# A change to a kernel

A Trainium2 kernel in Tile. Each change is traced through the code before it is run; then its result is given, and at the end why.

## The inputs

From the reference program:

~~~python
D_MODEL = 1024
BATCH = 1
SEQ = 512
DEPTH = 1
ATT_GROUPS = ((128, 1), (512, 4), (2048, 16))
ATT_HEADS_PER_GROUP = 4
ATT_HEADS = ATT_HEADS_PER_GROUP * len(ATT_GROUPS)
ATT_HEAD_DIM = 128
ATT_BLOCK = 128
ATT_W = ATT_HEADS * ATT_HEAD_DIM
ATT_OUT_W = ATT_HEADS_PER_GROUP * ATT_HEAD_DIM
RET_HEADS = 4
RET_QK_DIM = D_MODEL // RET_HEADS
RET_V_DIM = 2 * D_MODEL // RET_HEADS
RET_QK_W = RET_HEADS * RET_QK_DIM
RET_V_W = RET_HEADS * RET_V_DIM
RET_CHUNK = 128
D_FF = 4 * D_MODEL
IN_SPLITS = (ATT_W, ATT_W, ATT_W, RET_QK_W, RET_QK_W, RET_V_W, RET_V_W, D_MODEL, D_MODEL)
IN_W = sum(IN_SPLITS)
EPS = 1e-6
DEPTH_2 = 2
N_A_LAYERS = DEPTH_2 // 2
N_B_LAYERS = DEPTH_2 - N_A_LAYERS
EXPAND = 2
CONV_D = EXPAND * D_MODEL
CONV_WIDTH = 3
N_HEADS = 16
HEAD_DIM = D_MODEL // N_HEADS
N_KV_GROUPS = 4
HEADS_PER_GROUP = N_HEADS // N_KV_GROUPS
ATTN_D = N_HEADS * HEAD_DIM
KV_D = N_KV_GROUPS * HEAD_DIM
N_BRANCH = 3
N_KV_STREAMS = 6
ROT_DIM = HEAD_DIM // 4
N_LOCAL = 2
def setup_inputs(seed=0):
    out = dict(first_inputs(seed))
    for name, value in second_inputs(seed + 1).items():
        if name != "x":
            out[name + "_2"] = value
    return out
def setup_inputs(seed=0):
    import zlib
    import numpy as np
    out = dict(_drawn_inputs(seed))
    spreads = {}
    factors = {'norm1_g': 2.975,
     'q_norm_g': 8.0,
     'k_norm_g': 8.0,
     'ret_gn_g': 7.076,
     'ret_gn_b': 7.146,
     'norm2_g': 2.84,
     'a_norm_2': 21.392,
     'kv_norm_2': 64.0,
     'cmp_pos_k_2': 64.0,
     'cmp_w1_k_2': 27.696,
     'cmp_w2_k_2': 28.568,
     'cmp_pos_v_2': 124.109,
     'b_norm_2': 64.0,
     'final_norm_2': 162.093,
     'w_kv_2': 3.305,
     'cmp_w1_v_2': 8.0,
     'cmp_w2_v_2': 6.757,
     'b_w_in_2': 3.22,
     'b_w_out_2': 3.173}
    for name, (base, spread) in spreads.items():
        noise = np.random.default_rng([zlib.crc32(name.encode()), seed]).standard_normal(out[name].shape)
        drawn = base * np.exp(spread * noise) if base else spread * noise
        out[name] = jnp.asarray(drawn.astype(out[name].dtype))
    for name, factor in factors.items():
        out[name] = (out[name] * factor).astype(out[name].dtype)
    return out
~~~

## The kernel

This version passes the check below. Parts that the changes do not touch are left out, as marked.

~~~python
import math
from collections import deque
from contextlib import ExitStack
import numpy as np
import concourse.bass as bass
import concourse.tile as tile
from concourse import mybir
from concourse._compat import with_exitstack
from concourse.masks import make_identity
F32 = mybir.dt.float32
F32R = mybir.dt.float32r
BF16 = mybir.dt.bfloat16
I32 = mybir.dt.int32
AF = mybir.ActivationFunctionType
ALU = mybir.AluOpType
AX = mybir.AxisListType
PSUM = bass.MemoryType.PSUM
DRAM = bass.MemoryType.DRAM
S = 512
D = 1024
NEG = -1e30
EPS = 1e-6
RS = -1.0 / 8192
RATE = (3.2, 1.7, 1.7, 2.0)
import os
VEC = {}
# ... lines 27 to 31 left out
NVEC = sum(v[1] for v in VEC.values())
class Weights:
    def __init__(self, nc, pool, ahead=1, ahead_dma=2):
        self.nc, self.pool = nc, pool
        self.plan, self.raws, self.ready = [], deque(), deque()
        self.n_dma = self.n_split = self.n_out = 0
        self.ahead, self.ahead_dma = ahead, ahead_dma
        self.todo, self.lazy, self.sub = deque(), False, nc.vector
    def raws_in(self, pool, bufs):
        while self.raws:
            self._split()
        self.raw_pool, self.raw_bufs = pool, bufs
    def _dma(self):
# ... lines 45 to 49 left out
        for j in range(0, nk, kt):
            raw = self.raw_pool.tile([128, 1024], F32, tag="raw", name="raw", bufs=self.raw_bufs)
# ... lines 52 to 61 left out
    def _split(self):
# ... lines 63 to 66 left out
        for j, raw in parts:
            wh, wl = (
                self.pool.tile([128, 1024], F32R, tag=t, name=t, bufs=4)[:, :kt * n].rearrange("p (k c) -> p k c", k=kt)
                for t in ("wh", "wl"))
            def part(k, j=j, raw=raw, wh=wh, wl=wl):
                if gain is None:
                    nc.scalar.activation(wh[:, k], raw[:, k], AF.Copy)
                    self.sub.tensor_sub(wl[:, k], raw[:, k], wh[:, k].bitcast(F32))
                else:
                    gk = gain[:, j + k:j + k + 1]
                    nc.scalar.activation(wh[:, k], raw[:, k], AF.Copy, scale=gk)
                    nc.vector.scalar_tensor_tensor(
                        wl[:, k], raw[:, k], gk, wh[:, k].bitcast(F32), op0=ALU.mult, op1=ALU.subtract)
# ... lines 80 to 88 left out
    def step(self, n=1):
        for _ in range(n):
            if self.todo:
                self.todo.popleft()()
    def get(self):
        self.n_out += 1
        self.step(len(self.todo))
        while self.n_dma < min(self.n_out + self.ahead_dma, len(self.plan)):
            self._dma()
        while self.n_split < min(self.n_out + self.ahead, len(self.plan)):
            self._split()
        return self.ready.popleft()
@with_exitstack
def block_kernel(ctx, tc, I, out):
    nc = tc.nc
    V, A, G, PE = nc.vector, nc.scalar, nc.gpsimd, nc.tensor
    P = 128
    cp = ctx.enter_context(tc.tile_pool(name="cp", bufs=1))
    wp = ctx.enter_context(tc.tile_pool(name="wp", bufs=4))
    st = ctx.enter_context(tc.tile_pool(name="st", bufs=4))
    dr = ctx.enter_context(tc.tile_pool(name="dr", bufs=1, space=DRAM))
    psg = ctx.enter_context(tc.tile_pool(name="psg", bufs=4, space=PSUM))
    psa = ctx.enter_context(tc.tile_pool(name="psa", bufs=1, space=PSUM))
    xin = I["x"][0].rearrange("(t p) d -> p t d", p=P)
    vec = cp.tile([P, NVEC], F32, name="vec")
    A.dma_start(out=vec, in_=I["vecs"])
    ident = cp.tile([P, P], F32, name="ident")
    make_identity(nc, ident)
    def vcol(name, a=None, b=None):
        o, n = VEC[name]
        return vec[:, o + (a or 0):o + (n if b is None else b)]
    ws = Weights(nc, wp)
    bg = deque()
    def tick(n=1):
        for _ in range(n):
            while bg:
                try:
                    next(bg[0])
                    break
                except StopIteration:
                    bg.popleft()
    def finish(gen):
        while gen in bg:
            tick()
    def rsqrt(dst, src, n, by=V):
        a = st.tile([P, 24], F32, tag="rs_a", name="rs_a")[:, :n]
# ... lines 135 to 149 left out
    def split_T(dst_h, dst_l, t, src, gain=None):
        for b in range(2):
            ps = psa.tile([P, 4, P], F32, tag="tr", name="tr", bufs=2)
# ... lines 153 to 159 left out
            else:
                y = rp.tile([P, 4, P], F32, tag="gx", name="gx", bufs=2)
# ... lines 162 to 165 left out
    def norm(src, xs, scale=None, by=V):
        v = st.tile([P, 1], F32, tag="msq", name="msq")
        A.activation(xs, src, AF.Square, scale=1.0 if scale is None else scale, accum_out=v)
        V.tensor_scalar(v, v, 1.0 / D, EPS, op0=ALU.mult, op1=ALU.add)
        r = st.tile([P, 1], F32, tag="rstd", name="rstd")
        rsqrt(r, v, 1, by)
        if scale is not None:
            by.tensor_tensor(r, r, scale, op=ALU.mult)
        V.tensor_scalar(xs, src, r, RS, op0=ALU.mult, op1=ALU.mult)
    late = []
    def arrive(t, xs, gain=None):
        x = cur["x"]
        if t < 2:
            late.append(lambda: split_T(*x, t, xs, gain))
        else:
            split_T(*x, t, xs, gain)
    def mm3(ps, lh, ll, rh, rl, start, stop, check=True):
        PE.matmul(ps, lh, rh, start=start, stop=False, skip_group_check=not check)
        PE.matmul(ps, lh, rl, start=False, stop=False, skip_group_check=not check)
        PE.matmul(ps, ll, rh, start=False, stop=stop, skip_group_check=not check)
    def gemm7(op, evac):
        banks = {}
        for name, o, at_ in (("p1", "a11", "g0"), ("p7", "s3", "g1"), ("p4", "a22", "g1"), ("p5", "s1", "os"),
# ... lines 189 to 191 left out
            if new:
                banks[at_] = [psa.tile([P, 512], F32, tag=at_[i], name="g") if at_ == "os" else
                              psg.tile([P, 512], F32, tag="g", name="g") for i in range(2)]
# ... lines 195 to 201 left out
    def st_unit(w, k0, c0, sums):
        d = {f"w{a + 1}{b + 1}": (w, k0 + 512 * a, 4, [(c0 + 512 * b, 512)], None) for a in range(2) for b in range(2)}
        d.update({n: (sums[n], 0, 4, [(0, 512)], None) for n in sums})
        return [d[n] for n in ("w11", "t3", "t4", "t1", "t2", "w21", "w22")]
    def st_sums(w, k0, c0):
        q = {(a, b): w[k0 + 512 * a:k0 + 512 * a + 512, c0 + 512 * b:c0 + 512 * b + 512]
             for a in range(2) for b in range(2)}
        t = {n: dr.tile([512, 512], F32, name=f"{n}_{len(st_names)}") for n in ("t1", "t2", "t3", "t4")}
        st_names.append(0)
        def put(n, src):
            return lambda: G.dma_start(out=t[n], in_=src)
        def add(n, src):
            return lambda: G.dma_start(out=t[n], in_=src, accum_op=ALU.add)
        return t, [put("t1", q[0, 0]), put("t3", q[0, 1]), add("t1", q[0, 1]), add("t3", q[1, 1]),
                   put("t2", t["t1"]), add("t2", q[1, 1]), put("t4", t["t2"]), add("t4", q[1, 0])]
    def operands(make, hold, first, h, r0, r1, scratch):
        def put(name, src):
            if h == 0:
                hold[name] = [make(name, x) for x in "hl"]
            hi, lo = (x[:, 2 * h:2 * h + 2] for x in hold[name])
            A.activation(hi, src, AF.Copy)
            V.tensor_sub(lo, src, hi.bitcast(F32))
# ... lines 224 to 239 left out
        put("s4", s2)
    def acc7(u, first, last, done, before=False):
        res = cur["res"]
        lo, hi = slice(0, 512), slice(512, 1024)
        def add(dst, ps, op=ALU.add):
            V.tensor_tensor(dst, dst, ps, op=op)
        def add_u(i, u):
            add(res[:, 2 + i, hi], u, ALU.subtract)
            add(res[:, 2 + i, lo], u)
            add(res[:, i, hi], u, ALU.subtract)
# ... lines 250 to 273 left out
    def gemm(xs_mode, xk, nu, evac, pace=1, halves=None):
        banks = [psg.tile([P, 512], F32, tag="g", name="g") for _ in range(4)]
# ... lines 276 to 298 left out
    def job(units, fn):
        ws.plan.extend(units)
        jobs.append(fn)
    def U(w, k0, nk, cols, gain=None, per=4):
        return [(w, k0 + 128 * u, min(per, nk), cols, None if gain is None else vcol(gain, u, u + min(per, nk)))
                for u in range(0, nk, per)]
    xp = ctx.enter_context(tc.tile_pool(name="xp", bufs=1))
    def new_x():
        return (xp.tile([P, 8, S], F32R, tag="xh", name="xh"), xp.tile([P, 8, S], F32R, tag="xl", name="xl"))
    cur = {}
    def xk(k):
        return cur["x"][0][:, k], cur["x"][1][:, k]
    fa, fr = ExitStack(), ExitStack()
    rp = fr.enter_context(tc.tile_pool(name="rp", bufs=1))
    ws.raws_in(rp, 4)
    pa = fa.enter_context(tc.tile_pool(name="pa", bufs=1))
    def page(tag, bufs, dt=F32, shape=(P, 4, S)):
        return pa.tile(list(shape), dt, tag=tag, name=tag, bufs=bufs)
    w_in = I["w_in"][0]
    gq = cp.tile([P, 12], F32, name="gq")
    rg2 = cp.tile([P, 32], F32, name="rg2")
# ... lines 320 to 334 left out
    vdram = {g: dr.tile([S, 512], F32, name=f"vdram{g}") for g in (1, 2)}
    sdram = dr.tile([S, 16], F32, name="sdram")
    wdram = dr.tile([S, 8], F32, name="wdram")
    st12 = cp.tile([P, 4, 16], F32, name="st12")
    st0 = cp.tile([P, 4, 8], F32, name="st0")
    w12 = cp.tile([P, 4, 8], F32, name="w12")
    w0 = cp.tile([P, 4, 4], F32, name="w0")
    def qk_block(g, which, col):
        def run():
            raw = page("rk", 2)
            ssq = st.tile([P, 16], F32, tag="ssq", name="ssq")
            at[which, g] = (raw, ssq)
            def evac(t, ps):
                A.activation(raw[:, t], ps, AF.Copy)
                sq = pa.tile([P, 4, P], F32, tag="s2", name="sq", bufs=8)
                A.activation(sq, ps.rearrange("p (h d) -> p h d", h=4), AF.Square)
                V.tensor_reduce(ssq[:, 4 * t:4 * t + 4], sq, axis=AX.X, op=ALU.add)
            gemm(True, xk, 2, evac, 2)
        job(U(w_in, 0, 8, [(col + g * 512, 512)]), run)
    def v_block(g):
        def run():
# ... lines 356 to 358 left out
            def evac(t, ps):
                if g == 0:
                    A.activation(vp_[:, t], ps, AF.Copy)
                else:
                    tmp = pa.tile([P, 512], F32, tag="s2", name="vtmp", bufs=8)
                    A.activation(tmp, ps, AF.Copy)
                    G.dma_start(out=vd[t * P:(t + 1) * P, :], in_=tmp)
# ... lines 366 to 370 left out
    def s2(shape, name, dt=F32):
        return pa.tile(shape, dt, tag="s2", name=name, bufs=8)
    def attn(g):
        tab = pa.tile([P, 4, 256], F32, tag="tab", name="tab", bufs=1)
        n = 256 if g == 0 else 128
        nc.sync.dma_start(out=tab[:, :, :n], in_=I[f"c_alibi{g}"])
        T = {}
        for which in "kq":
            raw, ssq = at.pop((which, g))
            r = st.tile([P, 16], F32, tag="rk16", name="rk16")
# ... lines 381 to 387 left out
            for h in range(4):
                ps = psa.tile([P, 4, P], F32, tag="tr", name="tr", bufs=2)
# ... lines 390 to 404 left out
        for r in range(4):
# ... lines 406 to 414 left out
            for h0 in range(0, 4, hp):
                ps = psa.tile([P, hp, nk * P], F32, tag="s", name="s")
# ... lines 417 to 427 left out
            po = psa.tile([P, 512], F32, tag="o", name="o")
            for kb in range(nk):
                ps = psa.tile([P, 4, P], F32, tag="tr", name="tr", bufs=2)
# ... lines 431 to 441 left out
    def merge():
        sn = cp.tile([P, 4, 16], F32, name="sn")
        G.dma_start(out=sn, in_=sdram.rearrange("(t p) s -> p t s", p=P))
        wn = cp.tile([P, 4, 8], F32, name="wn")
        e = cp.tile([P, 3, 4, 4], F32, name="e3")
        f = cp.tile([P, 4, 4, 4], F32, name="f3")
# ... lines 448 to 470 left out
        for i in range(4):
            a = o0[:, i].rearrange("p (h d) -> p h d", h=4)
            V.tensor_tensor(a, a, w0[:, i, :, None].to_broadcast([P, 4, P]), op=ALU.mult)
            ps = psa.tile([P, 4, P], F32, tag="tr", name="tr", bufs=2)
# ... lines 475 to 478 left out
        for r in range(4):
# ... lines 480 to 486 left out
            ps = psa.tile([P, 4, P], F32, tag="tr", name="tr", bufs=2)
# ... lines 488 to 500 left out
    def merge_start():
        at["gen"] = merge()
        bg.append(at["gen"])
    job([], merge_start)
    ya = {}
    def gate_a(cb):
        def run():
            y = page("y", 2)
            ya[cb] = y
            gemm(False, xk, 2, lambda i, ps: A.activation(y[:, i], ps, AF.Tanh, scale=0.5), 2)
        job(U(w_in, 0, 8, [(10752 + cb * 512, 512)]), run)
    def proj_a(cb):
        def run():
            finish(at["gen"])
            oah, oal = at["oa"]
            y = ya[cb]
            gemm(False, lambda k: (oah[:, k], oal[:, k]), 1,
                 lambda i, ps: V.scalar_tensor_tensor(y[:, i], y[:, i], 1.0, ps, op0=ALU.add, op1=ALU.mult))
        job(U(I["w_proj_a"][0], 0, 4, [(cb * 512, 512)]), run)
# ... lines 520 to 526 left out
    def sum_some(n, after):
        if sum_steps:
            tiny = rp.tile([P, 64], F32, tag="tiny", name="tiny", bufs=1)
            guard = G.tensor_copy(tiny[:, 0:1], after[:, 0:1])
            with tc.issue_after(guard.ins):
                for _ in range(min(n, len(sum_steps))):
                    sum_steps.popleft()()
    bacc = rp.tile([P, 8, S], F32, tag="res", name="bacc")
    rt = {}
    def split2(hi, lo, ps):
        A.activation(hi, ps, AF.Copy)
        V.tensor_sub(lo, ps, hi.bitcast(F32))
    def ret_qk(h):
        def run():
            hi, lo = page("rk", 2, F32R), page("rk", 2, F32R)
            rt["qk", h] = (hi, lo)
            gemm(False, xk, 2, lambda i, ps: split2(hi[:, i], lo[:, i], ps))
            sum_some(4, hi[:, 0].bitcast(F32))
        job(U(w_in, 0, 8, [(4608 + h * 256, 256), (5632 + h * 256, 256)]), run)
    def ret_v(h):
        def run():
            hi, lo = page("tk", 2, F32R), page("tk", 2, F32R)
            rt["v", h] = (hi, lo)
            gemm(True, xk, 2, lambda i, ps: split2(hi[:, i], lo[:, i], ps))
            sum_some(4, hi[:, 0].bitcast(F32))
            rt["gen", h] = ret(h)
            bg.append(rt["gen", h])
        job(U(w_in, 0, 8, [(6656 + h * 512, 512)]), run)
    def ret(h):
        qh, ql = rt.pop(("qk", h))
        vh, vl = rt.pop(("v", h))
        dec = pa.tile([P, 4, 256], F32, tag="tab", name="dec", bufs=1).rearrange("p a b -> p (a b)")[:, :512]
# ... lines 559 to 561 left out
        for i in range(4):
            n = S - i * P
            ps = psa.tile([P, 512], F32, tag="s", name="s")[:, :n]
# ... lines 565 to 579 left out
        for t in range(4):
            ps = psa.tile([P, 512], F32, tag="os"[t % 2], name="o")
# ... lines 582 to 584 left out
            bs = st.tile([P, 6], F32, tag="bs", name="bs")
            mv = st.tile([P, 2], F32, tag="mv", name="mv")
            V.bn_stats(bs, ps)
            V.bn_aggr(mv, bs)
            rs = st.tile([P, 1], F32, tag="rs", name="rs")
# ... lines 590 to 603 left out
        for f in range(4):
            ps = psa.tile([P, 4, P], F32, tag="tr", name="tr", bufs=2)
# ... lines 606 to 615 left out
    def ret_g(h):
        def run():
            sg = page("o", 3)
            def evac(i, ps):
                A.activation(sg[:, i], ps, AF.Tanh, scale=0.5)
                V.scalar_tensor_tensor(sg[:, i], sg[:, i], 1.0, ps, op0=ALU.add, op1=ALU.mult)
            gemm(False, xk, 2, evac)
            rt["sg", h] = sg
            sum_some(4, sg[:, 0])
        job(U(w_in, 0, 8, [(8704 + h * 512, 512)]), run)
    def proj_b(h):
        def run(cb):
            finish(rt["gen", h])
            oh, ol = rt["o", h]
            def evac(i, ps):
                dst = bacc[:, 4 * cb + i]
                if h == 0:
                    A.activation(dst, ps, AF.Copy)
                else:
                    V.tensor_tensor(dst, ps, dst, op=ALU.add)
                if h == 3 and cb == 0:
                    blend(0, i, rt["th"][:, i])
            gemm(False, lambda k: (oh[:, k], ol[:, k]), 1, evac)
            rt["pb"] = 2 * h + cb
        for cb in range(2):
            job(U(I["w_proj_b"][0], h * 512, 4, [(cb * 512, 512)]), lambda cb=cb: run(cb))
    for cb in range(2):
        gate_a(cb)
# ... lines 644 to 653 left out
    def gate_b(cb):
        def run():
            if cb == 0:
                th = rt["th"] = page("rk", 2)
                gemm(False, xk, 2, lambda i, ps: A.activation(th[:, i], ps, AF.Tanh, scale=0.5))
                return
            def evac(i, ps):
                t = s2([P, 512], "tb")
                A.activation(t, ps, AF.Tanh, scale=0.5)
                blend(1, i, t)
            gemm(False, xk, 2, evac)
        job(U(w_in, 0, 8, [(11776 + cb * 512, 512)]), run)
    def blend(cb, i, t):
        if i == 0:
            ya["hl", cb] = [page(*(("tk", 2), ("o", 3))[cb], F32R) for _ in range(2)]
        hi, lo = ya["hl", cb]
        V.scalar_tensor_tensor(t, t, 1.0, bacc[:, 4 * cb + i], op0=ALU.add, op1=ALU.mult)
        V.tensor_tensor(t, t, ya[cb][:, i], op=ALU.add)
        A.activation(hi[:, i], t, AF.Copy)
        V.tensor_sub(lo[:, i], t, hi[:, i].bitcast(F32))
# ... lines 674 to 676 left out
    def w_out(cb):
        def run():
            if cb == 0:
                cur["res"] = rp.tile([P, 4, D], F32, tag="res", name="res")
                for t in range(4):
                    nc.scalar.dma_start(out=cur["res"][:, t], in_=xin[:, t])
            def evac(t, ps):
                dst = cur["res"][:, t, cb * 512:(cb + 1) * 512]
                V.scalar_tensor_tensor(dst, ps, 0.5, dst, op0=ALU.mult, op1=ALU.add)
                if cb == 1:
                    if t == 0:
                        cur["x"] = new_x()
                    split_T(*cur["x"], t, cur["res"][:, t], "norm2")
            def yk(k):
                hi, lo = ya["hl", k // 4]
                return hi[:, k % 4], lo[:, k % 4]
            gemm(True, yk, 2, evac)
        job(U(I["w_out"][0], 0, 8, [(cb * 512, 512)]), run)
    for cb in range(2):
# ... lines 696 to 698 left out
    def ffn_start():
        fa.close()
        ff["p"] = fb.enter_context(tc.tile_pool(name="pb", bufs=1))
        ff["u"] = fft("u", (P, 2, 512), "u", 1)
        r2 = ff["r2"] = st.tile([P, 4], F32, tag="r2", name="r2")
        for t in range(4):
            v = st.tile([P, 1], F32, tag="msq", name="msq")
            A.activation(fft("xs", (P, D), "r1", 2), cur["res"][:, t], AF.Square, accum_out=v)
            V.tensor_scalar(v, v, 1.0 / D, EPS, op0=ALU.mult, op1=ALU.add)
            V.reciprocal(r2[:, t:t + 1], v)
            V.tensor_scalar(cur["res"][:, t], cur["res"][:, t], v, None, op0=ALU.mult)
    def fft(name, shape, tag, bufs, dt=F32):
        return ff["p"].tile(list(shape), dt, tag=tag, name=name, bufs=bufs)
    job([], ffn_start)
    def operand_tile(pool, bufs):
        return lambda name, x: pool.tile([P, 4, 256], F32R, tag=name + x, name=name,
                                         bufs=bufs if name in ("a11", "s3") else 1)
    def scratch_tile(pool):
        return lambda: pool.tile([P, 2, 256], F32, tag="sT", name="sT", bufs=3)
    def up(b):
        def run():
# ... lines 720 to 722 left out
            def evac(i, ps):
                if b % 2 and i % 2 == 0:
                    ff["r1"] = fft("r1", (P, 2, S), "r1", 2)
                r = ff["r1"][:, i % 2] if b % 2 else ff["r0"][:, i]
                A.activation(r, ps, AF.Relu)
                A.activation(r, r, AF.Square)
                if i % 2:
                    operands(operand_tile(ff["p"], 2), ff[b // 2], b % 2 == 0, i // 2, ff["r0"][:, i - 1:i + 1],
                             ff.get("r1"), scratch_tile(ff["p"]))
            gemm(False, xk, 2, evac, halves="first" if b == 0 else None)
        job(U(I["w_up"][0], 0, 8, [(b * 512, 512)]), run)
    def down(q):
        def run():
            def done(t):
                if t == 2:
                    cur["x"] = new_x()
                if t == 2:
                    ff["xs"] = fft("xs", (P, 2, D), "r0", 1)
                xs = ff["xs"][:, t - 2] if t > 1 else fft("xs", (P, D), "r1", 2)
                norm(cur["res"][:, t], xs, ff["r2"][:, t:t + 1], G)
                arrive(t, xs, "anorm")
                V.tensor_scalar(cur["res"][:, t], cur["res"][:, t], ff["r2"][:, t:t + 1], None, op0=ALU.mult)
            gemm7(lambda name: ff[q][name], acc7(ff["u"], q == 0, q == 3, done, q == 2))
        job(st_unit(I["w_down"][0], q * 1024, 0, sums["down", q]), run)
    up(0), up(1)
# ... lines 748 to 755 left out
    hdram = dr.tile([S, D], F32, name="hdram")
    def conv_start():
        fb.close()
        cv["p"] = fc.enter_context(tc.tile_pool(name="pc", bufs=1))
        cv["u"] = cv["p"].tile([P, 2, 512], F32, name="u")
        cv["taps"] = cv["p"].tile([P, 64], F32, name="taps")
        V.tensor_scalar(cv["taps"][:, :48], vcol("conv"), 0.5, None, op0=ALU.mult)
    job([], conv_start)
    a_in, a_out = I["a_w_in_2"][0], I["a_w_out_2"][0]
    def conv_blocks(j):
        def c_run():
            cv["c", j] = cv["p"].tile([P, 4, S], F32, tag="c", name="c", bufs=3)
            gemm(False, xk, 2, lambda i, ps: A.activation(cv["c", j][:, i], ps, AF.Copy),
                 halves="last" if j == 0 else None)
        def u_run():
            c, taps = cv["c", j], cv["taps"]
            def evac(i, ps):
                vp_ = cv["p"].tile([P, S + 64], F32, tag="vp", name="vp", bufs=2)
                G.memset(vp_[:, 0:2], 0.0)
                V.tensor_mul(vp_[:, 2:S + 2], ps, c[:, i])
                o = 4 * j + i
                A.activation(c[:, i], vp_[:, 2:S + 2], AF.Copy, scale=taps[:, o + 32:o + 33])
                V.scalar_tensor_tensor(c[:, i], vp_[:, 1:S + 1], taps[:, o + 16:o + 17], c[:, i],
                                       op0=ALU.mult, op1=ALU.add)
                V.scalar_tensor_tensor(c[:, i], vp_[:, 0:S], taps[:, o:o + 1], c[:, i], op0=ALU.mult, op1=ALU.add)
            gemm(False, xk, 2, evac)
        def z_run():
            c = cv["c", j]
            def evac(i, ps):
                s = cv["p"].tile([P, S], F32, tag="s", name="s", bufs=2)
                A.activation(s, ps, AF.Tanh, scale=0.5)
                V.scalar_tensor_tensor(s, s, 1.0, ps, op0=ALU.add, op1=ALU.mult)
                G.tensor_mul(c[:, i], c[:, i], s)
            gemm(False, xk, 2, evac)
        def b_run():
            c = cv["c", j]
            if j % 2 == 0:
                cv["y", j // 2] = {}
            def evac(i, ps):
                V.tensor_mul(c[:, i], ps, c[:, i])
                if i % 2:
                    r0 = cv["c", j - j % 2][:, i - 1:i + 1]
                    operands(operand_tile(cv["p"], 1), cv["y", j // 2], j % 2 == 0, i // 2, r0, c[:, i - 1:i + 1],
                             scratch_tile(cv["p"]))
            gemm(False, xk, 2, evac)
        for o, fn in ((2048, c_run), (4096, u_run), (6144, z_run), (0, b_run)):
            if o == 0 and j == 2:
                conv_out(0)
            job(U(a_in, 0, 8, [(o + j * 512, 512)]), fn)
    def conv_out(m):
        def run():
            def done(t):
                if t == 2:
                    cur["x"] = new_x()
                if t % 2 == 0:
                    cv["xs"] = cv["p"].tile([P, 2, D], F32, tag="c", name="xs", bufs=3)
                norm(cur["res"][:, t], cv["xs"][:, t % 2], None, G)
                arrive(t, cv["xs"][:, t % 2])
                nc.scalar.dma_start(out=hdram[t * P:(t + 1) * P, :], in_=cur["res"][:, t])
            gemm7(lambda name: cv["y", m][name], acc7(cv["u"], m == 0, m == 1, done, m == 0))
        job(st_unit(a_out, m * 1024, 0, sums["out", m]), run)
    for j in range(4):
# ... lines 818 to 821 left out
    def nsa_start():
# ... lines 823 to 825 left out
        ws.raw_pool = n_["p"] = fd.enter_context(tc.tile_pool(name="pd", bufs=1))
        cm = n_["cmask"] = n_["p"].tile([P, 4, 32], F32, name="cmask")
        rp_ = n_["rope"] = n_["p"].tile([P, 4, 32], F32, name="rope")
        mk = n_["mask"] = n_["p"].tile([P, P], BF16, name="mask")
        ib = n_["ib"] = n_["p"].tile([P, P], BF16, name="ib")
# ... lines 831 to 837 left out
        n_["v"] = n_["p"].tile([P, 4, 2, 4, P], F32R, name="v")
        load_w1("k")
    def t8(name, shape, dt=F32):
        return n_["p"].tile(list(shape), dt, tag="t8", name=name, bufs=8)
    def t4(name, shape, dt=F32):
        return n_["p"].tile(list(shape), dt, tag="t4", name=name, bufs=3)
    def sm(name, shape, dt=F32):
        return n_["p"].tile(list(shape), dt, tag="p", name=name, bufs=8)
    def ms(name, shape, dt=F32):
        return n_["p"].tile(list(shape), dt, tag="ms", name=name, bufs=3)
    def load_w1(nm):
        n_["w1", nm] = []
        for o in range(2):
            w = t8("w1", (P, 8, 256))
            n_["w1", nm].append(w)
            nc.sync.dma_start(out=w, in_=I[f"cmp_w1_{nm}_2"][o * D:(o + 1) * D, :].rearrange("(i p) h -> p i h", p=P))
    job([], nsa_start)
    w_kv, b_in, b_out = I["w_kv_2"], I["b_w_in_2"][0], I["b_w_out_2"][0]
    def kc_run():
        ev = n_["ev"] = t8("ev", (P, 2, 4, 256))
        def evac(i, ps):
            src = ps.rearrange("p (m two) -> p two m", two=2)
            for e in range(2):
                for o in range(2):
                    dst = ev[64 * o:64 * o + 64, i // 2, 2 * (i % 2) + e]
                    (A.copy if o else V.tensor_copy)(dst, src[64 * e:64 * e + 64, o])
        gemm(False, xk, 2, evac, halves="last")
        bg.append(compress())
    def compress():
        ev = n_["ev"]
        kc = n_["kc"] = n_["p"].tile([P, 4, 2, 32], F32R, name="kc")
        vc = n_["vc"] = n_["p"].tile([P, 4, 2, P], F32, name="vc")
        V.memset(kc.bitcast(F32), 0.0)
        G.memset(vc, 0.0)
        for kv, nm in enumerate("kv"):
# ... lines 873 to 877 left out
            ph = psa.tile([P, 2, 124], F32, tag="o", name="ph")
            for i in range(16):
# ... lines 880 to 883 left out
                for hf in range(2):
                    PE.matmul(ph[:, hf], w1[i // 8][:, i % 8, hf * P:(hf + 1) * P], m.rearrange("p g n -> p (g n)"),
                              start=i == 0 and hf == 0, stop=i == 15 and hf == 1, skip_group_check=True)
                if i % 2:
                    yield
                if i == 7 and kv == 0:
                    load_w1("v")
            a, b = sm("ga", (P, 2, 124)), sm("gb", (P, 2, 124))
            A.activation(a, ph, AF.Square)
            V.tensor_scalar(a, a, 0.044715, 1.0, op0=ALU.mult, op1=ALU.add)
            V.tensor_mul(a, a, ph)
            A.activation(b, a, AF.Tanh, scale=math.sqrt(2.0 / math.pi))
            V.scalar_tensor_tensor(a, b, 1.0, ph, op0=ALU.add, op1=ALU.mult)
            yield
            if kv == 0:
                pk = psa.tile([P, 4, 31], F32, tag="o", name="pk")
                for hf in range(2):
                    PE.matmul(pk.rearrange("p g n -> p (g n)"), w2[:, hf], a[:, hf], start=hf == 0, stop=hf == 1)
                A.activation(kc[:, :, 0, :31], pk, AF.Copy, scale=0.5)
                V.scalar_tensor_tensor(kc[:, :, 1, :31], pk, 0.5, kc[:, :, 0, :31].bitcast(F32),
                                       op0=ALU.mult, op1=ALU.subtract)
            else:
                pv = psa.tile([P, 4, 64], F32, tag="o", name="pv")
# ... lines 907 to 910 left out
                for h in range(4):
                    dst = vc[32 * h:32 * h + 31, :, h // 2, 64 * (h % 2):64 * (h % 2) + 64]
                    if h == 1:
                        A.activation(dst, pv[:31], AF.Copy, scale=0.5)
                    else:
                        V.tensor_scalar(dst, pv[:31], 0.5, None, op0=ALU.mult)
            yield
    def rope(x, t, nh):
        ab = ms("rab", (P, 2, nh, 16))
        a, b = ab[:, 0], ab[:, 1]
        cs = n_["rope"][:, t, None, 0:16].to_broadcast([P, nh, 16])
        sn = n_["rope"][:, t, None, 16:32].to_broadcast([P, nh, 16])
        G.tensor_tensor(a, x[:, :, 0:16], cs, op=ALU.mult)
        G.tensor_tensor(b[:, :, 0:8], x[:, :, 8:16], sn[:, :, 0:8], op=ALU.mult)
        G.tensor_tensor(b[:, :, 8:16], x[:, :, 0:8], sn[:, :, 8:16], op=ALU.mult)
        G.tensor_tensor(x[:, :, 0:16], a, b, op=ALU.add)
    def kv_block(s, pace):
        def run():
            def evac(t, ps):
                k = n_["kr"][:, t, s]
                A.activation(k, ps[:, 0:256], AF.Copy)
                v = ps[:, 256:512].rearrange("p (g d) -> p g d", g=4)
                vh = n_["v"][:, t, s, :, 0:64]
                A.activation(vh, v, AF.Copy)
                V.tensor_sub(n_["v"][:, t, s, :, 64:128], v, vh.bitcast(F32))
                rope(k.rearrange("p (g d) -> p g d", g=4), t, 4)
            gemm(True, xk, 2, evac, pace)
        job(U(w_kv, 0, 8, [(512 + 512 * s, 512)], "kvnorm"), run)
    def gates_run():
        ps = psg.tile([P, 512], F32, tag="g", name="pgate")
        for u in range(2):
            w = ws.get()
            for k in range(4):
                xh_, xl_ = xk(4 * u + k)
                mm3(ps, w[k][0][:, :P], w[k][1][:, :P], xh_, xl_, u == 0 and k == 0, u == 1 and k == 3)
        gt = sm("gt", (48, S))
        A.activation(gt, ps[:48], AF.Tanh, scale=0.5)
        def rest():
            pt = psa.tile([P, 4, 48], F32, tag="tr", name="trg", bufs=2)
            for t in range(4):
                PE.transpose(pt[:, t], gt[:, t * P:(t + 1) * P], ident[:48, :48])
            gates = n_["gates"] = n_["p"].tile([P, 4, 48], F32, name="gates")
            V.tensor_scalar(gates, pt, 1.0, None, op0=ALU.add)
            yield
        bg.append(rest())
        bg.append(cmp_all(0))
    def gate3(t, h0, nh, b):
        return n_["gates"][:, t].rearrange("p (h b) -> p h b", b=3)[:, h0:h0 + nh, b]
    def q_split(dst, ps):
        for o in range(2):
            src = ps[64 * o:64 * o + 64]
            A.activation(dst[o][0:64], src, AF.Copy)
            V.tensor_sub(dst[o][64:128], src, dst[o][0:64].bitcast(F32))
    def q_run():
        n_["q", 0] = t8("q0", (P, 4, 512))
        gemm(True, xk, 2, lambda t, ps: A.activation(n_["q", 0][:, t], ps, AF.Copy, scale=0.125), 2)
    def qT(ps, g, pr, ts):
        for i, t in enumerate(ts):
            PE.transpose(ps[:, i], n_["q", g // 2][:, t, (2 * (g % 2) + pr) * P:(2 * (g % 2) + pr + 1) * P], ident)
    def cmp_all(cb):
# ... lines 971 to 973 left out
        for t in range(4):
            qu = []
            for gg in range(2):
                pq = psa.tile([P, 2, P], F32, tag="tr", name="trq", bufs=2)
                for pr in range(2):
                    qT(pq[:, pr:pr + 1], 2 * cb + gg, pr, [t])
                qu.append(ms("qu", (P, 4, P), F32R))
                q_split([qu[gg][:, o::2] for o in range(2)], pq)
            yield
# ... lines 983 to 985 left out
            ps = psg.tile([P, 8, 2, 32], F32, tag="g", name="sc")
            for gg in range(2):
                for h in range(4):
                    PE.matmul(ps[:, 4 * gg + h].rearrange("p j n -> p (j n)"), qu[gg][:, h],
                              n_["kc"][:, 2 * cb + gg].rearrange("p j n -> p (j n)"), start=True, stop=True)
            p = n_["p"].tile([P, 8, 32], F32, tag="pc", name="pc", bufs=1)
            m = st.tile([P, 8], F32, tag="cm", name="cm")
            d = st.tile([P, 8], F32, tag="cd", name="cd")
# ... lines 994 to 1006 left out
            def done(t=t, p=p):
                pt = psa.tile([P, 2, P], F32, tag="tr", name="trc", bufs=2)
                for gg in range(2):
                    PE.transpose(pt[:, gg], p[:, 4 * gg:4 * gg + 4].rearrange("p h n -> p (h n)"), ident)
                A.copy(n_["pct"][:, t, 2 * cb:2 * cb + 2], pt)
            yield
        done()
    def z_evac(sz, ps):
        A.activation(sz, ps, AF.Tanh, scale=0.5)
        V.scalar_tensor_tensor(sz, sz, 1.0, ps, op0=ALU.add, op1=ALU.mult)
    job(U(w_kv, 0, 8, [(0, 512)], "kvnorm"), kc_run)
# ... lines 1018 to 1021 left out
    def q_fill():
        n_["q", 1] = t8("q1", (P, 4, 512))
        for b in range(2):
            w = ws.get()
            for t in range(4):
                ps = psg.tile([P, 256], F32, tag="g", name="pq")
                for k in range(8):
                    xh_, xl_ = xk(k)
                    sl = slice(t * P, (t + 1) * P)
                    mm3(ps, xh_[:, sl], xl_[:, sl], w[k][0], w[k][1], k == 0, k == 7)
                    if k % 2 and k < 7:
                        yield
                A.activation(n_["q", 1][:, t, b * 256:(b + 1) * 256], ps, AF.Copy, scale=0.125)
                yield
    def z_fill(*bs):
        for b in bs:
            n_["sz", b] = t4("sz", (P, 2, S))
            w = ws.get()
            for f in range(2):
                ps = psg.tile([P, 512], F32, tag="g", name="pz")
# ... lines 1042 to 1049 left out
    def bo_tile(t, cb, w, kk):
        while any((k // 2, t) not in ydone for k in kk):
            yield
        ps = psg.tile([P, 512], F32, tag="g", name="pbo")
        for i, (k, (wh_, wl_)) in enumerate(zip(kk, w)):
            y = n_["y", k // 2][:, :, k % 2, t * P:(t + 1) * P]
            mm3(ps, y[:, 0], y[:, 1], wh_, wl_, i == 0, i == len(kk) - 1)
            if i < len(kk) - 1:
                yield
        dst = cur["res"][:, t, cb * 512:(cb + 1) * 512]
        V.scalar_tensor_tensor(dst, ps, 0.25, dst, op0=ALU.mult, op1=ALU.add)
        yield
    def bo_fill():
        for cb in range(2):
            w = ws.get()
            for t in (3, 2, 1, 0):
                yield from bo_tile(t, cb, w, range(4))
    ydone = set()
    def bo_last():
# ... lines 1069 to 1077 left out
        for t in (3, 2, 1, 0):
            o = t4("o", (P, D))
            src = cur["res"][:, t]
            v = st.tile([P, 2], F32, tag="fsq", name="fsq")
# ... lines 1082 to 1091 left out
            r = st.tile([P, 1], F32, tag="rstd", name="rstd")
            rsqrt(r, v[:, 0:1], 1)
            for cb in range(2):
                half = slice(cb * 512, cb * 512 + 512)
                if t == 0 and cb:
                    V.tensor_scalar(o[:, half], o[:, half], r, None, op0=ALU.mult)
                else:
                    A.activation(o[:, half], o[:, half], AF.Copy, scale=r)
                (nc.sync if t or cb else nc.scalar).dma_start(out=out[0, t * P:(t + 1) * P, half], in_=o[:, half])
    def k_build(g, s):
        if s == 0:
            n_["kh"] = t8("kh", (P, 2, 2, S), F32R)
        kh = n_["kh"]
        k2 = ms("k2", (P, 4, 2, 64))
        G.tensor_copy(k2, n_["kr"][:, :, s, None, g * 64:(g + 1) * 64].to_broadcast([P, 4, 2, 64]))
        ps = psa.tile([P, 4, P], F32, tag="tr", name="trk", bufs=2)
        for t in range(4):
            PE.transpose(ps[:, t], k2[:, t].rearrange("p a b -> p (a b)"), ident)
        ps = ps.rearrange("p t c -> p (t c)")
        A.activation(kh[:, 0, s], ps, AF.Copy)
        V.tensor_sub(kh[:, 1, s], ps, kh[:, 0, s].bitcast(F32))
    def q_build(g, pr):
        if pr == 0:
            n_["qs"] = t8("qs", (P, 4, S), F32R)
        qs = n_["qs"]
        ps = psa.tile([P, 4, P], F32, tag="tr", name="trq", bufs=2)
        qT(ps, g, pr, range(4))
        q_split([qs[:, 2 * pr + o] for o in range(2)], ps.rearrange("p t c -> p (t c)"))
    units = [(g, t, s) for g in range(4) for t in (3, 2, 1, 0) for s in range(2)]
    at_ = {"live": 0}
    later = deque()
    def width(t):
        return 4 >> (0, 1, 2, 2)[t]
    def s_stream():
        for i, (g, t, s) in enumerate(units):
            if t == 3 and s == 0:
                if g == 2:
                    while bg:
                        tick()
                for b in range(2):
                    yield 0
                    q_build(g, b)
                for b in range(2):
                    yield 0
                    k_build(g, b)
            n, hp = (t + 1) * P, width(t)
            qs, kh = n_["qs"], n_["kh"]
            m = st.tile([P, 4], F32, tag="am", name="am")
            d = st.tile([P, 4], F32, tag="ad", name="ad")
            pp = at_[i] = []
            for h0 in range(0, 4, hp):
                yield 1
                ps = psg.tile([P, hp, n], F32, tag="g", name="ps")
                p = sm("p", (P, hp, n))
                for h in range(hp):
                    PE.matmul(ps[:, h, t * P:], n_["ib"], n_["mask"], start=h == 0, stop=False, skip_group_check=True)
                    for j in range(2):
                        PE.matmul(ps[:, h], qs[:, h0 + h, t * P:(t + 1) * P], kh[:, j, s, :n], start=False,
                                  stop=j == 1, skip_group_check=True)
                V.tensor_reduce(m[:, h0:h0 + hp], ps, axis=AX.X, op=ALU.max, negate=True)
                for h in range(hp):
                    A.activation(p[:, h], ps[:, h], AF.Exp, bias=m[:, h0 + h:h0 + h + 1],
                                 accum_out=d[:, h0 + h:h0 + h + 1])
                    pp.append(p[:, h])
            def scale(i=i, pp=pp, d=d, g=g, t=t, s=s, n=n):
                at_["scaled"] = i
                V.reciprocal(d, d)
                V.tensor_tensor(d, d, gate3(t, 4 * g, 4, 1 + s), op=ALU.mult)
                for h in range(4):
                    if h == 1:
                        A.activation(pp[h], pp[h], AF.Copy, scale=d[:, h:h + 1])
                    else:
                        G.tensor_tensor(pp[h], pp[h], d[:, h:h + 1].to_broadcast([P, n]), op=ALU.mult)
            later.append(scale)
    steps = [(i, kb) for i, (g, t, s) in enumerate(units) for kb in range(t + 1)]
    def pT(j):
        i, kb = steps[j]
        g, t, s = units[i]
        assert at_["scaled"] >= i
        pp = at_[i]
        tr = psa.tile([P, 4, P], F32, tag="tr", name="trp", bufs=2)
        for h in range(4):
            PE.transpose(tr[:, 2 * (h % 2) + h // 2], pp[h][:, kb * P:(kb + 1) * P], ident)
        ph = n_["p"].tile([P, 4, P], F32R, tag="ph", name="ph", bufs=2)
        pl = n_["p"].tile([P, 4, P], F32R, tag="pl", name="pl", bufs=2)
        A.activation(ph, tr, AF.Copy)
        if kb == t:
            at_["live"] -= 4 // width(t)
        return ph, pl, tr
    def pv(j, ph, pl):
        i, kb = steps[j]
        g, t, s = units[i]
        v = n_["v"]
        if s == 0 and kb == 0:
            n_["po"] = psa.tile([P, 2, 2, P], F32, tag="so"[t % 2], name="po")
        po = n_["po"]
        for c, x in enumerate((ph, pl)):
            PE.matmul(po.rearrange("p a b c -> p (a b c)"), v[:, kb, s, g], x.rearrange("p a b -> p (a b)"),
                      start=s == 0 and kb == 0 and c == 0, stop=s == 1 and kb == t and c == 1, skip_group_check=True)
        if s == 0 and kb == 0:
            for pr in range(2):
                for o in range(2):
                    PE.matmul(po[64 * o:64 * o + 64, o, pr], n_["vc"][:, g, pr, 64 * o:64 * o + 64],
                              n_["pct"][:, t, g], start=False, stop=False, skip_group_check=True)
        if s == 1 and kb == t:
            later.append(lambda: y_1(g, t, po))
    def y_1(g, t, po):
        sl = slice(t * P, (t + 1) * P)
# ... lines 1200 to 1203 left out
        def y_2():
            for o in range(2):
                own = slice(64 * o, 64 * o + 64)
                V.tensor_tensor(y[own], y[own], po[own, o], op=ALU.add)
            V.tensor_tensor(y, y, n_["sz", g][:, :, sl], op=ALU.mult)
            A.activation(yh, y, AF.Copy)
            def y_3():
                V.tensor_sub(yl, y, yh.bitcast(F32))
                ydone.add((g, t))
            later.append(y_3)
        later.append(y_2)
    def nsa_attn():
        while bg:
            tick()
        ws.lazy, ws.sub = True, G
        fill = deque()
        ss = s_stream()
        want = [next(ss)]
        def s_next(n):
            for _ in range(n):
                if want[0] is None or at_["live"] + want[0] > 8:
                    return
                at_["live"] += want[0]
                want[0] = next(ss, None)
        def more(n=1):
            for _ in range(n):
                while fill:
                    try:
                        next(fill[0])
                        break
                    except StopIteration:
                        fill.popleft()
        def deferred():
            for _ in range(len(later)):
                later.popleft()()
        def enter(g):
            while fill:
                more()
            if g == 0:
                fill.append(z_fill(0, 1))
                fill.append(q_fill())
            if g == 1:
                bg.append(cmp_all(1))
                fill.append(z_fill(2, 3))
            if g == 2:
                n_["x2"] = new_x()
                r = cur["res"] = n_["x2"][1].bitcast(F32).rearrange("p k s -> p (k s)").rearrange(
                    "p (t d) -> p t d", t=4)
                for t in range(4):
                    nc.scalar.dma_start(out=r[:, t], in_=hdram[t * P:(t + 1) * P, :])
                fill.append(bo_fill())
            if g == 3:
                fill.append(bo_last())
            if g < 2:
                n_["y", g] = t8("y", (P, 2, 2, S), F32R)
            else:
                n_["y", g] = n_["x2"][0][:, 4 * (g - 2):4 * (g - 1)].rearrange("p (a b) c -> p a b c", a=2)
        enter(0)
        for _ in range(12):
            s_next(2)
            more(1)
            deferred()
        nxt, g0, acc = None, 0, 0.0
        for j in range(len(steps)):
            if nxt is None:
                nxt = pT(j)
                V.tensor_sub(nxt[1], nxt[2], nxt[0].bitcast(F32))
            cur_ = nxt
            nxt = None
            g = units[steps[j][0]][0]
            if g != g0:
                enter(g)
                g0 = g
            if j + 1 < len(steps):
                nxt = pT(j + 1)
            s_next(2)
            if nxt:
                V.tensor_sub(nxt[1], nxt[2], nxt[0].bitcast(F32))
            deferred()
            ws.step()
            tick()
            acc += RATE[g]
            more(int(acc))
            acc -= int(acc)
            pv(j, cur_[0], cur_[1])
        while later:
            deferred()
        while fill:
# ... lines 1292 to 1306 left out
def _constants():
# ... lines 1308 to 1335 left out
    c = {k: np.ascontiguousarray(v, dtype=f) for k, v in c.items()}
    return c
_INS = [
    "x", "w_in", "w_proj_a", "w_proj_b", "w_out", "w_up", "w_down", "a_w_in_2", "a_w_out_2", "w_kv_2",
    "cmp_w1_k_2", "cmp_w2_k_2", "cmp_w1_v_2", "cmp_w2_v_2", "b_w_in_2", "b_w_out_2", "final_norm_2",
]
def _cols(a):
    return np.ascontiguousarray(a).reshape(-1, 128).T
def _arrays(inputs):
    a = {n: np.ascontiguousarray(inputs[n]) for n in _INS}
    a["vecs"] = np.ascontiguousarray(np.concatenate([
        _cols(inputs["norm1_g"]), _cols(inputs["norm2_g"]), _cols(inputs["a_norm_2"]), _cols(inputs["kv_norm_2"]),
        _cols(inputs["b_norm_2"]), _cols(inputs["q_norm_g"]), _cols(inputs["k_norm_g"]),
        _cols(inputs["ret_gn_g"]), _cols(inputs["ret_gn_b"]), _cols(inputs["a_conv_w_2"]),
        _cols(inputs["cmp_pos_k_2"]), _cols(inputs["cmp_pos_v_2"])], axis=1))
    a.update(_constants())
    return a
def build(nc, arrays):
    I = {n: nc.dram_tensor(f"in_{n}", a.shape, mybir.dt.from_np(a.dtype), kind="ExternalInput").ap()
         for n, a in arrays.items()}
    out = nc.dram_tensor("out_0", (1, S, D), F32, kind="ExternalOutput").ap()
    with tile.TileContext(nc) as tc:
        block_kernel(tc, I, out)
def kernel(**inputs):
    import concourse.bacc as bacc
    from concourse.bass_utils import run_bass_kernel_spmd
    nc = bacc.Bacc("TRN2", target_bir_lowering=False, num_devices=1)
    arrays = _arrays(inputs)
    build(nc, arrays)
    r = run_bass_kernel_spmd(nc, [{f"in_{n}": a for n, a in arrays.items()}], core_ids=[0])
    return r.results[0]["out_0"]
~~~

## The check

Each version is built for the chip and then run in the instruction-level simulator with its race detector on. The run must end, and the outputs must be finite and agree with the reference within bounds. A version can fail by a data race, a semaphore race, a deadlock, NaN or inf, wrong values, a read of memory that it has not written, or a refusal by the build. The simulator fills memory that was never written with NaN and refuses most reads of bytes that still belong to an earlier tile. Tile gives a tile its slot at its first write; tiles of one tag take their slots in the order in which the code first writes them, while other ready work may be reordered; a deadlock over slots is found when the kernel is built. The race detector takes semaphore waits and drains, with what follows from them, as order. Queue order serves between TensorE's matmuls and transposes, except in the row-tile case below; on another engine it does not order a compute instruction's write after an earlier compute instruction's read, whatever the distance. It also counts as data races, when nothing orders them, two engines on one PSUM bank and 32-partition quadrant, reads included; two matmuls from different row tiles of one tiling mode into one bank and quadrant; and two Pool instructions in which different Q7 cores both read or both write the same 16 partitions, the cores being counted from each operand's start partition. A wait on an engine's compute instruction covers its earlier compute instructions. Most reads of SBUF or PSUM bytes last written under another tensor's name are refused, padding included.

## Change 1, to the kernel above

~~~diff
--- before.py
+++ after.py
@@ -1118,7 +1118,7 @@
         qT(ps, g, pr, range(4))
         q_split([qs[:, 2 * pr + o] for o in range(2)], ps.rearrange("p t c -> p (t c)"))
     units = [(g, t, s) for g in range(4) for t in (3, 2, 1, 0) for s in range(2)]
-    at_ = {"live": 0}
+    at_, scales = {"live": 0, "j": -3}, {}
     later = deque()
     def width(t):
         return 4 >> (0, 1, 2, 2)[t]
@@ -1153,7 +1153,10 @@
                     A.activation(p[:, h], ps[:, h], AF.Exp, bias=m[:, h0 + h:h0 + h + 1],
                                  accum_out=d[:, h0 + h:h0 + h + 1])
                     pp.append(p[:, h])
-            def scale(i=i, pp=pp, d=d, g=g, t=t, s=s, n=n):
+            def scale(i=i, pp=pp, d=d, g=g, t=t, s=s, n=n, put_off=True):
+                if put_off and at_["j"] + 2 < len(steps) and steps[at_["j"] + 2][0] < i:
+                    later.append(lambda me=scales[i]: me(put_off=False))
+                    return
                 at_["scaled"] = i
                 V.reciprocal(d, d)
                 V.tensor_tensor(d, d, gate3(t, 4 * g, 4, 1 + s), op=ALU.mult)
@@ -1162,6 +1165,7 @@
                         A.activation(pp[h], pp[h], AF.Copy, scale=d[:, h:h + 1])
                     else:
                         G.tensor_tensor(pp[h], pp[h], d[:, h:h + 1].to_broadcast([P, n]), op=ALU.mult)
+            scales[i] = scale
             later.append(scale)
     steps = [(i, kb) for i, (g, t, s) in enumerate(units) for kb in range(t + 1)]
     def pT(j):
@@ -1270,6 +1274,7 @@
                 V.tensor_sub(nxt[1], nxt[2], nxt[0].bitcast(F32))
             cur_ = nxt
             nxt = None
+            at_["j"] = j
             g = units[steps[j][0]][0]
             if g != g0:
                 enter(g)
~~~

### Trace

1. The hunks in order.
 - `at_, scales = {"live": 0, "j": -3}, {}`: a step counter and a dictionary of closures, in Python at build time only.
 - `scale` gains `put_off=True` and an early exit that appends a lambda to `later`. The instructions it emits (on `d`, tag "ad", and on `pp[h]`, tag "p") may therefore be emitted later.
 - `scales[i] = scale`: registers the closure before `later.append(scale)`.
 - `at_["j"] = j`: set in the main loop after the first `pT(j)` and before `enter`, `pT(j + 1)`, `s_next` and `deferred`.
 No engine, shape, dtype, pool or buffer count changes.

2. Warm-up: does j = -3 misindex `steps`? `at_["j"] + 2` is -1, which is below `len(steps)`, so `steps[-1][0]` is read. That is the last unit, 4·4·2 - 1 = 31. `31 < i` is false for every i from 0 to 31, so nothing is put off in the 12 rounds. Units finished there are scaled in the same round as before, and `at_["scaled"]` reaches at least 0 before `pT(0)` exactly as it used to.

3. Names in the put-off call. When `scale` runs, `scales[i]` has been stored, because the store precedes `later.append(scale)`. The lambda binds it through `me=scales[i]`, so a later i in the generator cannot replace it. `me(put_off=False)` keeps the defaults i, pp, d, g, t, s and n, all bound at definition. `steps` is defined before `nsa_attn` runs. One call is put off at most once, since `put_off=False` skips the test.

4. Does `deferred` run the lambda in the same trip? `range(len(later))` is fixed at entry, and the lambda goes to the right end, so it runs in the next trip. Two scales put off together keep their order; a newer scale appended by the next `s_next` stands behind them. Thus `at_["scaled"]` still rises monotonically, and the assertion's use of one maximum remains sound.

5. Can `pT` read probabilities not yet scaled? In trip j, put-off requires `steps[j + 2][0] < i`. Trip j+1 emits `pT(j + 2)`, whose unit is below i, and then calls `deferred`, which emits the scale. Trip j+2 emits `pT(j + 3)`, the first step that may belong to i. Take j = 0: steps 0 to 3 belong to unit 0 (t=3, four kb), steps 4 to 7 to unit 1. A unit 1 scale reached at j = 1 sees step 3, unit 0, and is put off; it runs in trip 2, and `pT(4)` comes in trip 3. At j = 2 it sees step 4, unit 1, `1 < 1` is false, and it runs at once. The scale always precedes the transposes in the code, so Tile orders them as write then read.

6. Last trips. There are 4·2·(4+3+2+1) = 80 steps. At j = 78 the first test gives 80 < 80, false, so no put-off and no index past the end. At j = 77 `steps[79][0]` is 31, never below i. `while later` therefore terminates.

7. Slots of `d`: tag "ad" in `st`, four buffers. Could the fifth unit's first `accum_out` be emitted before the delayed scale of the first? One trip calls `s_next(2)`, two generator advances. Units at t=0 take one chunk (`width` 4), at t=1 two, at t=2 and 3 four. At worst units (g,0,0) and (g,0,1) both finish in one trip. The next trip then has only `yield 0` build stages of the next group or early chunks of one t=3 unit. So at most three `d` tiles stand between emission and scale, below four. No cycle.

8. Slots of "p", eight buffers: `live` rises in `s_next` and falls in `pT` at `kb == t`; neither reads the scale. A slot's last reader is still that unit's last transpose, which step 5 puts after the scale. The eight-chunk accounting is untouched.

9. Neighbours. The delayed work is a Vector reciprocal and multiply, one ScalarE Copy and three Pool multiplies with all operands in SBUF, so Pool touches no PSUM. It is in place at full 128 partitions, so each Q7 core stays on its own 16, as the Trainium skill's GPSIMD page gives the mapping. `n_["gates"]` is written by `rest`, which `while bg: tick()` drains before the loop. The y_1, y_2, y_3 chain is never put off, so `ydone` moves no later. Semaphores are Tile's own and follow the new emission order.

10. Forecast. `cmp_all`, `y_1` and `bo_last` are partly left out, and nothing in the delay reaches them by a printed line. The riskiest new access is the delayed in-place write of `pp[h]` ahead of `pT`; the single put-off with `steps[at_["j"] + 2][0] < i` closes it. A pass is expected.

Verdict before the run: it passes the check (chance of passing: 94 in 100).

### Result

The version passed the check. It also gave the right result on a Trainium2 chip.

## Why change 1 passed

A near version produced NaN or inf:

~~~text
NonfiniteError: ad_13784 has 245 nonfinite elements, 47.8515625%
~~~

From that version to this one:

~~~diff
--- before.py
+++ after.py
@@ -1119,5 +1119,5 @@
         q_split([qs[:, 2 * pr + o] for o in range(2)], ps.rearrange("p t c -> p (t c)"))
     units = [(g, t, s) for g in range(4) for t in (3, 2, 1, 0) for s in range(2)]
-    at_ = {"live": 0, "j": -3}
+    at_, scales = {"live": 0, "j": -3}, {}
     later = deque()
     def width(t):
@@ -1156,5 +1156,5 @@
             def scale(i=i, pp=pp, d=d, g=g, t=t, s=s, n=n, put_off=True):
                 if put_off and at_["j"] + 2 < len(steps) and steps[at_["j"] + 2][0] < i:
-                    later.append(lambda: scale(put_off=False))
+                    later.append(lambda me=scales[i]: me(put_off=False))
                     return
                 at_["scaled"] = i
@@ -1166,4 +1166,5 @@
                     else:
                         G.tensor_tensor(pp[h], pp[h], d[:, h:h + 1].to_broadcast([P, n]), op=ALU.mult)
+            scales[i] = scale
             later.append(scale)
     steps = [(i, kb) for i, (g, t, s) in enumerate(units) for kb in range(t + 1)]
~~~

The easiest break is a put-off scale acting on another unit. `s_stream` redefines `scale` for each unit, and a bare name in a lambda is looked up when the lambda runs. In the near version, `lambda: scale(put_off=False)` runs after later `s_next` advances. A unit finished by then has rebound the name, so that newer unit is scaled, possibly twice, and the put-off one is not. The assertion misses this, because the newer call sets `at_["scaled"]` even higher.

The message fits: 245 elements at 47.8515625% means 512 elements, the [128, 4] tile of tag "ad". One call sets `d` to the reciprocal times a gate. A second call on that `d` takes the reciprocal of zero wherever a gate is zero; `gates` is a tanh plus 1.0, so saturation likely gave such zeros. The message does not name the unit.

`lambda me=scales[i]: me(put_off=False)` with `scales[i] = scale` fixes the callee by unit, and `i` is itself a default argument. Timing holds too: a put-off in trip j needs `steps[at_["j"] + 2][0] < i`. Trip j+1 emits `pT(j + 2)` and then the scale, before `pT(j + 3)`. The deciding rule is Python's name binding, seen in the code.

The trace in hindsight. The forecast was right. Step 3 decided it: it bound the callee through `me=scales[i]` and saw that a later unit cannot replace it, which is the line by which the near version differs. Step 5 closed the other risk, the order of scale before `pT`. The 80 steps and the end test at j = 77 and 78 recount correctly. Step 7's bound of three `d` tiles, below four, also holds. The pass settles that no slot cycle or early transpose arises. Step 10 named left-out lines in `cmp_all`, `y_1` and `bo_last`, but the verdict did not rest on them.

To carry over. When a change defers a closure that a generator or loop redefines, check that the callback binds its own instance at the time it is queued, and that it runs before the first consumer; an assertion on a running maximum does not prove either.
